# A change to a kernel

A Trainium2 kernel in raw Bass. Each change is traced through the code before it is run; then its result is given, and at the end why.

## The inputs

From the reference program:

~~~python
D_MODEL = 1024
BATCH = 1
SEQ = 256
DEPTH = 2
N_MIXERS = 2
N_META = 16
GDN_HEADS = 8
GDN_HEAD_DIM = 128
GDN_WIDTH = GDN_HEADS * GDN_HEAD_DIM
GDN_CONV = 4
CHUNK = 64
META_PAD = (-N_META) % CHUNK
SC_WIDTH = D_MODEL
SC_CONV = 3
D_FF = 2816
FFN_CONV = 3
N_LAYERS_A = (DEPTH + 1) // 2
N_LAYERS_B = DEPTH // 2
ALPHA = (2.0 * DEPTH) ** 0.25
BETA_INIT = (8.0 * DEPTH) ** -0.25
LN_EPS = 1e-5
RMS_EPS = 1e-6
L2_EPS = 1e-6
DEPTH_2 = 1
FOURIER_GROUPS = 4
FOURIER_WIDTH = D_MODEL // 2
FOURIER_GROUP_DIM = FOURIER_WIDTH // FOURIER_GROUPS
MLA_HEADS = 8
QK_NOPE_DIM = 64
QK_ROPE_DIM = 32
V_HEAD_DIM = (D_MODEL // 2) // MLA_HEADS
Q_LORA_RANK = 384
KV_LORA_RANK = 256
Q_BLOCK = 128
ROPE_THETA = 10000.0
NORM_EPS = 1e-6
N_ADA = 9
W_IN_COLS = FOURIER_WIDTH + Q_LORA_RANK + KV_LORA_RANK + QK_ROPE_DIM + 2 * D_MODEL
SPLIT_1 = FOURIER_WIDTH
SPLIT_2 = SPLIT_1 + Q_LORA_RANK
SPLIT_3 = SPLIT_2 + KV_LORA_RANK
SPLIT_4 = SPLIT_3 + QK_ROPE_DIM
_drawn_inputs = setup_inputs
def setup_inputs(seed=0):
    out = dict(first_inputs(seed))
    for name, value in second_inputs(seed + 1).items():
        if name != "x":
            out[name + "_2"] = value
    return out
def setup_inputs(seed=0):
    import zlib
    import numpy as np
    out = dict(_drawn_inputs(seed))
    spreads = {}
    factors = {'a_norm': 8.0,
     'ada_b_2': 4.644,
     'ffn1_norm_2': 8.0,
     'mix_norm_2': 8.0,
     'q_norm_2': 8.0,
     'w_q_up_2': 8.0,
     'kv_norm_2': 8.0,
     'w_kv_up_2': 4.573,
     'w_mla_out_2': 4.599,
     'ffn2_norm_2': 64.0,
     'final_norm_2': 8.847}
    for name, (base, spread) in spreads.items():
        noise = np.random.default_rng([zlib.crc32(name.encode()), seed]).standard_normal(out[name].shape)
        drawn = base * np.exp(spread * noise) if base else spread * noise
        out[name] = __import__('jax').numpy.asarray(drawn.astype(out[name].dtype))
    for name, factor in factors.items():
        out[name] = (out[name] * factor).astype(out[name].dtype)
    return out
~~~

## The kernel

This version passes the check below. Parts that the changes do not touch are left out, as marked.

~~~python
from contextlib import ExitStack
import numpy as np
import concourse.bass as bass
from concourse import mybir
F32 = mybir.dt.float32
F32R = mybir.dt.float32r
I32 = mybir.dt.int32
ALU = mybir.AluOpType
ACT = mybir.ActivationFunctionType
AX = mybir.AxisListType
P = 128
D = 1024
LINE = 64
ARENA = 1291 * LINE
KT = D // P
SEQ = 256
META = 16
TOK = SEQ + META
D_FF = 2816
FT = D_FF // P
# ... lines 21 to 25 left out
LN_EPS, RMS_EPS, L2_EPS, NORM_EPS = 1e-5, 1e-6, 1e-6, 1e-6
SM_SCALE = 96 ** -0.5
# ... lines 28 to 30 left out
TOP, HALF = LEVELS - 1, P // 2
# ... lines 32 to 62 left out
N_F0 = 260
N_B = 258
N_F1 = 256
SLOTS = 4
SLOT_BLOCKS = FT // 2
# ... lines 68 to 70 left out
        self.name, self.first, self.units, self.blocks = name, first, units, blocks
def plan():
    first, out = 0, []
    for name, units, blocks in [
        ("a_in", 32, KT), ("a_out", 8, KT), ("up0", 2 * FT, KT), ("down0", 16, SLOT_BLOCKS),
        ("b_cx", 16, KT), ("b_gate", 8, KT), ("b_out", 8, KT), ("up1", 2 * FT, KT), ("down1", 16, SLOT_BLOCKS),
        ("up2", 2 * FT, KT), ("down2", 16, SLOT_BLOCKS), ("mix", 48, KT),
        ("up3", 2 * FT, KT), ("down3", 16, SLOT_BLOCKS),
    ]:
# ... lines 80 to 82 left out
PHASES = plan()
PH = {p.name: p for p in PHASES}
# ... lines 85 to 91 stand in the diff
Y_AT = {0: 0, 1: KT, 2: 2 * KT, 3: 3 * KT, 5: 4 * KT, 7: 5 * KT}
N_SH = SEQ + 2
HID_AT = {"up0": 0, "b_gate": FT, "up1": FT + KT, "up2": 2 * FT + KT, "up3": 3 * FT + KT}
SUMS_AT = {0: 0, 1: 7, 2: 14, 3: 21, 4: 28, 5: 36, 6: 43, 7: 51}
LN_AHEAD = 3
IDLE_PRODUCTS = {0: (3, 4), 1: (3, 4), 2: (3, 4), 3: (3, 4), 5: (3, 4), 7: (0, 0)}
SC_REST, SC_REST2, SC_VAR, SC_GUESS, SC_TMP, SC_RSTD = range(320, 344, 4)
LN_PHASES = ("a_out", "down0", "b_out", "down1")
RAW_TILES = {"a_out": 3, "down0": 2, "b_out": 3, "down1": 2}
# ... lines 101 to 103 left out
X_LAT, X_UF, X_GA, X_Q, X_K, X_V, X_GB, X_GC, X_FO, X_MO, X_OUT = 1, 6, 10, 14, 17, 19, 20, 28, 32, 36, 40
RHS_AT = {"x": 0, "gdn": 8, "ln0": 16, "ln1": 24, "ln2": 32, "rms0": 40, "rms1": 48, "rms2": 56}
# ... lines 106 to 113 left out
V_ACONV = _place(24 * 4)
V_FCONV = _place(2 * FT * 3)
V_BCONV = _place(KT * 3)
V_LN = _place(8 * KT)
# ... lines 118 to 121 left out
V_ADAB = _place(9 * KT)
V_NORM = _place(4 * KT)
V_QN = _place(3)
V_KVN = _place(2)
V_INVF = _place(1)
V_SIGN = _place(1)
N_VEC = _at
def build(nc, io):
    ctx = ExitStack()
    with ctx:
        sem = lambda name: ctx.enter_context(nc.semaphore(name))
# ... lines 133 to 136 left out
        def new(name, shape, dt=F32):
            size = int(np.prod(shape[1:])) * 4
            size = (size + LINE - 1) // LINE * LINE
            spot[0] += size
            return at(name, shape, dt, spot[0] - size)
        spot[0] += LINE // 2
        raw = new("raw", [P, SLOTS, SLOT_BLOCKS * P])
        whi = new("whi", [P, SLOTS, SLOT_BLOCKS * P], F32R)
        wlo = new("wlo", [P, SLOTS, SLOT_BLOCKS * P], F32R)
# ... lines 146 to 148 left out
        xb = new("xb", [P, KT, TOK])
        hhi = new("hhi", [P, KT, TOK], F32R)
        hlo_at = spot[0]
        hlo = new("hlo", [P, KT, TOK], F32R)
        sqb = at("sqb", [P, KT, TOK], F32, hlo_at)
        arena = spot[0]
        aboth = new("aboth", [P, 2, FT, TOK], F32R)
        ahi, alo = aboth[:, 0, :, :], aboth[:, 1, :, :]
        cb = new("cb", [P, D])
# ... lines 158 to 163 stand in the diff
        ring = new("ring", [P, 2, D])
        tb = new("tb", [P, 2, TOK])
        ab = new("ab", [P, 2, TOK])
        sb = new("sb", [P, 2, TOK])
        cm = new("cm", [P, N_CONST, P])
        vec = new("vec", [P, N_VEC])
        small = new("small", [P, 512])
# ... lines 171 to 193 left out
        norms = at("norms", [P, P], F32, ring_at + 1024 + TOK * 4)
# ... lines 195 to 230 left out
        ps = [ctx.enter_context(nc.psum_tensor(f"ps{i}", [P, 512], F32)) for i in range(8)]
        raw_loaded = [sem(f"raw_loaded{s}") for s in range(SLOTS)]
        hi_split = sem("hi_split")
        lo_split = sem("lo_split")
        unit_done = sem("unit_done")
        tiles_read = sem("tiles_read")
        ld_x, ld_small, ld_pos, ld_cm, ld_ada = [sem(f"ld_x{j}") for j in range(KT // 2)], sem("ld_small"), sem("ld_pos"), sem("ld_cm"), [sem("ld_ada0"), sem("ld_ada1")]
        ld_c = sem("ld_c")
        ada_done = sem("ada_done")
        rhs_hi, rhs_ready = sem("rhs_hi"), sem("rhs_ready")
        a_tap, a_conv, a_act = sem("a_tap"), sem("a_conv"), sem("a_act")
        f_tap, f_conv, f_gate, hid_hi, hid_ready = sem("f_tap"), sem("f_conv"), sem("f_gate"), sem("hid_hi"), sem("hid_ready")
        mean_mm, xc_ready, sq_ready, var_mm, y_ready, hf_ready = (sem(n) for n in ("mean_mm", "xc_ready", "sq_ready", "var_mm", "y_ready", "hf_ready"))
        sum_ready, guess_ready, eps_ready = sem("sum_ready"), sem("guess_ready"), sem("eps_ready")
        dve_step, act_step = sem("dve_step"), sem("act_step")
        out_ready, out_done = sem("out_ready"), sem("out_done")
        sums = sb[:, 1, :]
        v_ready, sq_sum, rest_col, rest_row, rstd_col, rstd_row = (sem(n) for n in ("v_ready", "sq_sum", "rest_col", "rest_row", "rstd_col", "rstd_row"))
# ... lines 249 to 262 left out
        q_mm, q_read, k_mm, k_read, v_mm, v_read = (sem(n) for n in ("q_mm", "q_read", "k_mm", "k_read", "v_mm", "v_read"))
        rope_ready, s_mm, m_ready2, p_exp, p_ready, t_mm, t_read, o_mm, o_hi, o_ready, gates_ready, lat_v, lat_guess, late_g, late_u = (sem(n) for n in ("rope_ready", "s_mm", "m_ready2", "p_exp", "p_ready", "t_mm", "t_read", "o_mm", "o_hi", "o_ready", "gates_ready", "lat_v", "lat_guess", "late_g", "late_u"))
        ld_dft, ang_ready, cs_ready, y_hi, y_lo = (sem(n) for n in ("ld_dft", "ang_ready", "cs_ready", "y_hi", "y_lo"))
        warm_ready = sem("warm_ready")
# ... lines 267 to 272 stand in the diff
            return x[:].rearrange("p a n -> p (a n)")[:, 0:2 * SEQ]
        def col(i):
            return vec[:, bass.ds(i, 1)]
# ... lines 276 to 288 left out
        def ln_shift(i):
# ... lines 290 to 295 stand in the diff
            return lambda m: small[:, 72 + KT * i + m:73 + KT * i + m]
# ... lines 297 to 312 left out
        def halves_at(bank, n, part=slice(0, P)):
# ... lines 314 to 316 left out
        def split_hi(act, t, s, blocks):
            if not blocks:
                return
            act.wait_ge(raw_loaded[s], t * 16 + 16)
            if not isinstance(t, int) or t:
                act.wait_ge(unit_done, t * SLOTS + (s + 1 - SLOTS))
            nc.scalar.activation(whi[:, s, 0:blocks * P], raw[:, s, 0:blocks * P], ACT.Copy).then_inc(hi_split, 1)
        def split_lo(dve, t, s, blocks):
            if not blocks:
                return
            dve.wait_ge(hi_split, t * SLOTS + (s + 1))
            nc.vector.tensor_tensor(wlo[:, s, 0:blocks * P], raw[:, s, 0:blocks * P],
                                    whi[:, s, 0:blocks * P], ALU.subtract).then_inc(lo_split, 1)
        def steps(eng, phase, body, done=0):
            t0, n = phase.first // SLOTS, phase.units // SLOTS
            after = BLOCKS_AFTER.get(phase.name, 0)
            whole = n if after == phase.blocks else n - 1
            with eng.Fori(done, whole) as i:
                body(i + t0, i, phase.blocks)
            if whole < n:
                body(n - 1 + t0, n - 1, after)
# ... lines 338 to 348 left out
        block = ctx.enter_context(nc.Block())
# ... lines 350 to 395 left out
            pool.wait_ge(tiles_read, SLOTS + PH["up0"].first)
# ... lines 397 to 405 left out
        def _(act):
# ... lines 407 to 604 left out
            def act_before_ln(i, name, n):
                phase = PH[name]
                per = 2 if phase.blocks == SLOT_BLOCKS else 1
                t0, k, after = phase.first // SLOTS, phase.units // SLOTS, BLOCKS_AFTER[name]
                if name != "a_out":
                    mine(nc.scalar.activation(small[:, 314:315], eps_of(LN_EPS), ACT.Abs_reciprocal_sqrt))
                def square(m):
                    act.wait_ge(xc_ready, i * KT + m + 1)
# ... lines 613 to 618 stand in the diff
                        square(KT - 1)
                    split_hi(act, t0 + u // SLOTS + 1, u % SLOTS, phase.blocks if u // SLOTS < k - 1 else after)
                    tiles = (u + 1) // per
# ... lines 622 to 630 left out
            def act_norm(i, n, eps, shift, version=None):
# ... lines 632 to 639 left out
                else:
                    act.wait_ge(var_mm, i + 1)
                    nc.scalar.activation(sc(SC_GUESS, g), first_of(5, g), ACT.Abs_reciprocal_sqrt, bias=eps_of(eps)).then_inc(guess_ready, 1)
# ... lines 643 to 656 stand in the diff
                        if i == 3:
                            nc.scalar.activation(hhi[:, m, 0:n], xb[:, m, 0:n], ACT.Identity, bias=small[:, SHIFT_A + m:SHIFT_A + m + 1],
                                                 scale=a_of(0)(m)).then_inc(rhs_hi, 1)
                        nc.scalar.activation(hf[:, m, 0:n], xb[:, m, 0:n], ACT.Identity, bias=shift(m)).then_inc(hf_ready, 1)
# ... lines 661 to 672 left out
                def body(t, i, blocks, split=0):
                    for p in range(2):
                        s0, s1 = 2 * p, 2 * p + 1
                        j = i * 2 + p
                        if s0 >= split:
                            split_hi(act, t + 1, s0, blocks)
                        act.wait_ge(late_g, j + (LATE_AT[name] + 1))
                        nc.scalar.activation(sb[:, p, 0:SEQ], tb[:, p, 0:SEQ], ACT.Silu, bias=small[:, 302 + p:303 + p]).then_inc(f_gate, 1)
                        if s1 >= split:
                            split_hi(act, t + 1, s1, blocks)
                        act.wait_ge(late_u, j + (LATE_AT[name] + 1))
                        nc.scalar.activation(ahi[:, j, 0:SEQ], ab[:, p, 0:SEQ], ACT.Copy).then_inc(hid_hi, 1)
# ... lines 685 to 687 left out
            def act_down_squares(name, i):
                def body(t, j, blocks):
                    for s in range(0, SLOTS, 2):
                        last = isinstance(j, int) and s == SLOTS - 2
                        split_hi(act, t + 1, s, blocks)
                        if not last:
                            split_hi(act, t + 1, s + 1, blocks)
                        m = j * 2 + s // 2
                        act.wait_ge(tiles_read, t * SLOTS + (SLOTS + s + 2))
                        nc.scalar.activation(sqb[:, m, 0:SEQ], hf[:, m, 0:SEQ], ACT.Square).then_inc(sq_ready, 1)
                        if name == "down2":
                            a_ = 72 + KT + m
                            nc.scalar.activation(rhi[:, m, 0:SEQ], hf[:, m, 0:SEQ], ACT.Copy,
                                                 scale=small[:, a_:a_ + 1] if isinstance(m, int) else small[:, bass.ds(m + (72 + KT), 1)]).then_inc(own_hi, 1)
                        if last:
                            split_hi(act, t + 1, s + 1, blocks)
                mine(nc.scalar.activation(small[:, 314:315], eps_of(RMS_EPS), ACT.Abs_reciprocal_sqrt))
                steps(act, PH[name], body)
            act_before_ln(0, "a_out", N_A)
            act_ln(0, N_A, "ln0")
# ... lines 708 to 726 stand in the diff
            act_hidden("up1", N_F1, V_FCONV + FT * 3)
            act_before_ln(3, "down1", N_F1)
            act_ln(3, N_F1)
# ... lines 730 to 867 left out
        def _(dve):
            mine = Steps(dve, dve_step)
            def step(instruction):
                mine(instruction)
                mine.after()
# ... lines 873 to 1093 left out
            def dve_ada(o, r):
                dve.wait_ge(ld_ada[r], (o // 2) * 16 + 16)
                nc.vector.scalar_tensor_tensor(ring[:, r, :], ring[:, r, :], 1.0, cb[:], ALU.mult, ALU.mult,
                                               accum_out=small[:, bass.ds(o + 440, 1)]).then_inc(ada_done, 1)
            def dve_residual(norm, name, n, off):
                phase = PH[name]
                per = 2 if phase.blocks == SLOT_BLOCKS else 1
                t0, k, after, raw_tiles = phase.first // SLOTS, phase.units // SLOTS, BLOCKS_AFTER[name], RAW_TILES[name]
                shift, squares = tb[:, 0, 0:n], sb[:, 0, 0:n]
                x_of = lambda m: xb[:, m, 0:n]
                h_of = lambda m: hf[:, m, off:off + n]
                def lo_of(u):
                    split_lo(dve, t0 + u // SLOTS + 1, u % SLOTS, phase.blocks if u // SLOTS < k - 1 else after)
                def sum_up(m):
# ... lines 1108 to 1112 left out
                    nc.vector.tensor_tensor(sums[:, 0:n], x_of(0) if m == 1 else sums[:, 0:n], x_of(m), ALU.add).then_inc(sum_ready, 2 if m == 1 else 1)
                def square_up(m):
                    dve.wait_ge(sq_ready, norm * KT + m + 1)
                    if m > 1:
# ... lines 1117 to 1122 stand in the diff
                for m in range(KT):
                    u = (m + 1) * per - 1
                    if m == KT - 1 and per == 2:
                        lo_of(u - 1)
                    dve.wait_ge(unit_done, phase.first + u + 1)
                    bank = ps[(u - per + 1) % SLOTS][:, 0:n]
# ... lines 1129 to 1131 left out
                    if m < raw_tiles and name == "down1":
# ... lines 1133 to 1154 left out
                    for j in range(u - per + 1, u + 1):
                        if per == 1 and m == KT - 3:
                            break
                        lo_of(j)
                        if per == 2 and j == u - 1:
# ... lines 1160 to 1167 stand in the diff
                        if m >= SHIFT_TILES:
                            sum_up(m)
                        for j in range(raw_tiles):
# ... lines 1171 to 1173 left out
                            nc.vector.tensor_tensor(x_of(j), x_of(j), shift, ALU.subtract).then_inc(xc_ready, 1)
                        centre_residual(m + 1)
                    while m >= raw_tiles and squared <= m:
# ... lines 1177 to 1183 stand in the diff
                        s0, s1 = 2 * p, 2 * p + 1
                        j = i * 2 + p
# ... lines 1186 to 1203 left out
                steps(dve, PH[name], body)
            def dve_norm(i, n, src, eps, gain, shift, version=None, dst=None, meanwhile=None, between=None, amid=None):
                g = groups_of(n)
# ... lines 1207 to 1213 stand in the diff
                    dve.wait_ge(rest_col, i + 1)
                    step(nc.vector.tensor_tensor(sc(SC_REST2, g), sc(SC_REST, g), sc(SC_REST, g), ALU.mult))
                    if between:
# ... lines 1217 to 1224 stand in the diff
                    step(nc.vector.tensor_tensor(sc(SC_TMP, g), sc(SC_VAR, g), sc(SC_TMP, g), ALU.mult))
# ... lines 1226 to 1240 stand in the diff
                                                ALU.mult).then_inc(y_ready, 1)
                    return
                for m in range(KT):
                    if i < 4:
                        mine.after(centred[m])
# ... lines 1246 to 1251 stand in the diff
                            amid()
# ... lines 1253 to 1259 stand in the diff
            for i in range(4):
                mine(nc.vector.tensor_scalar(vec[:, V_LN + 2 * i * KT:V_LN + (2 * i + 1) * KT], vec[:, V_LN + 2 * i * KT:V_LN + (2 * i + 1) * KT],
# ... lines 1262 to 1264 left out
            rest_of_splits = dve_residual(0, "a_out", N_A, TOK - N_A)
            dve_ln(0, N_A, "ln0", splits=rest_of_splits)
            dve.wait_ge(c_ready, 1)
# ... lines 1268 to 1283 stand in the diff
                    nc.vector.scalar_tensor_tensor(xb[:, m, 0:N_B], tb[:, p, 1:N_B + 1], col(m * 3 + (V_BCONV + 1)),
                                                   xb[:, m, 0:N_B], ALU.mult, ALU.add).then_inc(f_conv, 1)
# ... lines 1286 to 1293 stand in the diff
                    dve.wait_ge(unit_done, t * SLOTS + (s + 1))
                    nc.vector.tensor_tensor(ab[:, s % 2, 0:N_B], xb[:, m, 0:N_B], ps[s][:, 2:N_F0], ALU.mult).then_inc(tiles_read, 1)
                    split_lo(dve, t + 1, s, blocks)
                    dve.wait_ge(hid_hi, m + (HID_AT["b_gate"] + 1))
# ... lines 1298 to 1323 stand in the diff
                for v in range(u, u + k):
                    nxt = v + SLOTS
                    split_lo(dve, M0 + nxt // SLOTS, nxt % SLOTS, KT)
# ... lines 1327 to 1346 left out
            def add_squares(norm, m):
                dve.wait_ge(sq_ready, m + (norm * KT + 1))
                dve.wait_ge(sum_ready, m + (SUMS_AT[norm]))
                nc.vector.tensor_tensor(sums[:, 0:SEQ], sums[:, 0:SEQ], {4: xb, 6: qt}.get(norm, sqb)[:, m, 0:SEQ], ALU.add).then_inc(sum_ready, 1)
# ... lines 1351 to 1390 left out
            def dve_hidden_late(name, spare=None):
                def body(t, i, blocks, banks=ps, one_split=False):
                    for p in range(2):
# ... lines 1394 to 1411 left out
                        nc.vector.tensor_tensor(alo[:, j, 0:SEQ], ab[:, p, 0:SEQ], ahi[:, j, 0:SEQ], ALU.subtract).then_inc(hid_ready, 1)
                t0 = PH[name].first // SLOTS
# ... lines 1414 to 1429 stand in the diff
                rows, dst = (slice(64, 96), krot[64:96, :]) if u == 0 else (slice(0, P), lat[:, u - X_LAT, :])
                nc.vector.tensor_copy(small[:, 290 + u:291 + u], b_[:, SEQ:SEQ + 1])
                nc.vector.tensor_tensor(dst, b_[rows, 0:SEQ], scale_row[rows, :], ALU.mult).then_inc(mix_scaled, 1)
# ... lines 1433 to 1611 left out
        def _(pe):
            def unit(t, s, blocks, n, rhi, rlo, out=None, first=True, last=True, k0=0, k_wait=None, spare=False):
                pe.wait_ge(lo_split, t * SLOTS + (s + 1))
                if first and not spare:
                    pe.wait_ge(tiles_read, t * SLOTS + (s + 1))
                out = ps[s][:, 0:n] if out is None else out
                for k in range(blocks):
                    if k_wait is not None:
                        k_wait(k)
                    w = slice(k * P, (k + 1) * P)
                    nc.tensor.matmul(out, whi[:, s, w], rhi(k0 + k), start=first and k == 0, stop=False)
                    nc.tensor.matmul(out, whi[:, s, w], rlo(k0 + k), start=False, stop=False)
                    ins = nc.tensor.matmul(out, wlo[:, s, w], rhi(k0 + k), start=False, stop=last and k == blocks - 1)
                ins.then_inc(unit_done, 1)
            def first_step(t, n, version, norm=None, until=SLOTS):
# ... lines 1627 to 1636 left out
                for s in range(ahead):
                    for k in range(KT):
                        if s == 0:
                            pe.wait_ge(rhs_ready, RHS_AT[version] + k + 1)
                        ins = nc.tensor.matmul(ps[s][:, 0:n], whi[:, s, k * P:(k + 1) * P], hlo[:, k, 0:n], start=False, stop=k == KT - 1)
                    ins.then_inc(unit_done, 1)
                for s in range(ahead, until):
# ... lines 1644 to 1650 stand in the diff
                    first_step(t0, n, version, norm)
                done = 1 if version else 0
                if norm == 4:
                    for s in range(SLOTS):
                        unit(t0 + 1, s, KT, n, lambda k: hhi[:, k, 0:n], lambda k: hlo[:, k, 0:n],
                             out=ps[6 + s][:, 0:n] if s < 2 else None, spare=s < 2)
                    done = 2
                with pe.Fori(t0 + done, t0 + phase.units // SLOTS) as t:
                    for s in range(SLOTS):
                        unit(t, s, KT, n, lambda k: hhi[:, k, 0:n], lambda k: hlo[:, k, 0:n])
# ... lines 1661 to 1916 left out
            def down(name, n, norm=None):
# ... lines 1918 to 1946 left out
                if norm in (5, 7):
                    t1 = t0 + PH[name].units // SLOTS - 1
# ... lines 1949 to 1961 left out
                for u in range(PH[name].units):
                    half(t0 + u // SLOTS, u % SLOTS, (lambda k: squares_mm(norm, n) if k == SLOT_BLOCKS - 1 else None) if u == PH[name].units - 1 else None,
# ... lines 1964 to 1970 stand in the diff
            def norm_sums(i, n):
                pe.wait_ge(sq_ready, i * KT + KT)
                columns(5, sqb[:, KT - 1, :], n, False, True).then_inc(var_mm, 1)
# ... lines 1974 to 1978 left out
            def columns(bank, x, n, start, stop):
                for j in range(groups_of(n)):
                    last = nc.tensor.matmul(ps[bank][:, j * P:(j + 1) * P], x[:, group(n, j)], cm[:, C_MEAN, :],
                                            start=start and j == 0, stop=stop and j == groups_of(n) - 1)
                return last
            def row(bank, at_, n, ready, count):
                pe.wait_ge(ready, count)
                for j in range(groups_of(n)):
                    last = nc.tensor.transpose(ps[bank][:, group(n, j)], sc(at_ + j, 1).to_broadcast([P, P]), ident)
                return last
# ... lines 1989 to 1997 left out
            def last_tile_mm(i, n):
# ... lines 1999 to 2004 left out
                else:
# ... lines 2006 to 2009 left out
                    columns(4, xb[:, KT - 1, :], n, False, True).then_inc(mean_mm, 1)
                pe.wait_ge(sq_ready, i * KT + KT)
                columns(5, ab[:, (KT - 1) % 2, :], n, False, True).then_inc(var_mm, 1)
                row(6, SC_REST, n, rest_col, i + 1).then_inc(rest_row, 1)
# ... lines 2014 to 2019 stand in the diff
            for u in range(SLOTS - 1, 2 * SLOTS):
                unit(t0 + u // SLOTS, u % SLOTS, KT, N_A, lambda k: hhi[:, k, 0:N_A], lambda k: hlo[:, k, 0:N_A])
# ... lines 2022 to 2028 stand in the diff
                def k_wait(k):
                    if u == 0:
                        pe.wait_ge(hid_ready, HID_AT["b_gate"] + k + 1)
                return k_wait
# ... lines 2033 to 2135 left out
            for u in range(SLOTS, X_GA + 2):
                if u < 2 * SLOTS:
# ... lines 2138 to 2144 stand in the diff
                    last.then_inc(lat_mm, 1)
            for u in range(X_GA + 2, X_Q):
# ... lines 2147 to 2304 left out
    vec = np.zeros((P, N_VEC), np.float32)
# ... lines 2306 to 2319 left out
    norms = np.stack([a["ffn1_norm_2"][0], a["mix_norm_2"][0], a["ffn2_norm_2"][0], a["final_norm_2"]])
# ... lines 2321 to 2329 left out
    u_f, q_lat, kv_lat, k_rope, gate = np.split(w, [512, 896, 1152, 1184], axis=1)
# ... lines 2331 to 2358 left out
    f["vec"][64:96, V_INVF] = np.tile(inv.astype(np.float32), 2)
# ... lines 2360 to 2374 left out
~~~

## The check

Each version is built for the chip and then run in the instruction-level simulator with its race detector on. The run must end, and the outputs must be finite and agree with the reference within bounds. A version can fail by a data race, a semaphore race, a deadlock, NaN or inf, wrong values, a read of memory that it has not written, or a refusal by the build. The simulator fills memory that was never written with NaN and refuses most reads of bytes that still belong to an earlier tile.

## Change 1, to the kernel above

~~~diff
--- before.py
+++ after.py
@@ -85,7 +85,9 @@
 UNITS = PHASES[-1].first + PHASES[-1].units
 BLOCKS_AFTER = {p.name: q.blocks for p, q in zip(PHASES, PHASES[1:])}
 ADA_OPS = 9 * KT
-ADA_AT = {"up0": 0, "down0": FT, "b_cx": FT + 16, "b_gate": FT + 24, "up1": FT + 28}
+ADA_AT = {"up0": 0, "down0": FT, "b_cx": FT + 6, "b_gate": FT + 10, "up1": FT + 14, "down1": 2 * FT + 14, "up2": 2 * FT + 20}
+ADA_TILES, ADA_STEP = 6, 7
+EARLY_MODS = 7 * KT
 CONV_AT = {"up0": 0, "b_cx": FT, "up1": FT + KT}
 GATE_AT = {"up0": 0, "up1": FT, "up2": 2 * FT, "up3": 3 * FT}
 LATE_AT = {"up2": 0, "up3": FT}
@@ -158,6 +160,8 @@
         rhi = new("rhi", [P, KT, TOK], F32R)
         rlo = new("rlo", [P, KT, TOK], F32R)
         scale_row = new("scale_row", [P, SEQ])
+        rest_sb = new("rest_sb", [P, TOK])
+        root_sb = new("root_sb", [P, TOK])
         assert spot[0] <= arena + ARENA
         spot[0] = arena + ARENA
         ring_at = spot[0]
@@ -267,6 +271,7 @@
         own_hi, own_lo, scale_ready, mix_scaled, mix_shifted = (sem(n) for n in ("own_hi", "own_lo", "scale_ready", "mix_scaled", "mix_shifted"))
         lat_summed = sem("lat_summed")
         dft_hi, u_hi, dft_split, u_split, pf_split = (sem(n) for n in ("dft_hi", "u_hi", "dft_split", "u_split", "pf_split"))
+        pre_hi, pre_lo, rows_copied, cx_scaled = (sem(n) for n in ("pre_hi", "pre_lo", "rows_copied", "cx_scaled"))
         c_ready, b_tap, lo_added = sem("c_ready"), sem("b_tap"), sem("lo_added")
         ogb = at("ogb", [P, HEADS, N_A], F32, arena)
         def wide(x):
@@ -290,6 +295,9 @@
             return lambda m: col(V_LN + (2 * i + 1) * KT + m)
         def ln_gain(i):
             return lambda m: col(V_LN + 2 * i * KT + m)
+        def ln_rows(i):
+            g = V_LN + 2 * i * KT
+            return vec[:, g:g + KT], vec[:, g + KT:g + 2 * KT]
         def shifts(i):
             return small[:, 3 * KT * i:3 * KT * i + KT].unsqueeze(2).to_broadcast([P, KT, 2])
         def a_of(i):
@@ -613,6 +621,12 @@
                     if m >= 2:
                         act.wait_ge(sq_sum, i * (KT - 1) + max(2, m - 1))
                     nc.scalar.activation(ab[:, m % 2, 0:n], xb[:, m, 0:n], ACT.Square).then_inc(sq_ready, 1)
+                    if i == 1:
+                        nc.scalar.activation(rhi[:, m, 0:n], xb[:, m, 0:n], ACT.Copy, scale=ln_gain(1)(m)).then_inc(pre_hi, 1)
+                if i == 1:
+                    act.wait_ge(xc_ready, KT + 1)
+                    nc.scalar.activation(rhi[:, :, n], ln_rows(1)[0], ACT.Copy, scale=-1.0).then_inc(pre_hi, 1)
+                    nc.scalar.activation(rhi[:, :, n + 1], ln_rows(1)[1], ACT.Copy).then_inc(pre_hi, 1)
                 done = 0
                 for u in range(phase.units):
                     if u == phase.units - 1:
@@ -643,14 +657,24 @@
                 if i == 5:
                     act.wait_ge(rstd_row, 5)
                     nc.scalar.activation(scale_row[:, :], ps[7][:, 0:SEQ], ACT.Copy).then_inc(scale_ready, 1)
+                if i == 1:
+                    act.wait_ge(rest_row, 2)
+                    nc.scalar.activation(rest_sb[:, 0:n], ps[6][:, 0:n], ACT.Copy).then_inc(rows_copied, 1)
+                    act.wait_ge(rstd_row, 2)
+                    nc.scalar.activation(root_sb[:, 0:n], ps[7][:, 0:n], ACT.Copy).then_inc(rows_copied, 1)
                 if version:
                     for m in range(KT):
                         if i == 5 and m == KT // 2:
                             split_hi(act, PH["mix"].first // SLOTS + 1, 0, KT)
+                        if i == 1 and m >= KT // 2 and m % 2 == 0:
+                            split_hi(act, PH["b_cx"].first // SLOTS + 1, m // 2 - 2, KT)
                         act.wait_ge(y_ready, Y_AT[i] + m + 1)
                         nc.scalar.activation(hhi[:, m, 0:n], xb[:, m, 0:n], ACT.Identity, bias=shift(m)).then_inc(rhs_hi, 1)
                 if i == 3:
                     nc.scalar.activation(hhi[:, :, SEQ:N_SH], shifts(0), ACT.Copy)
+                if i == 1:
+                    for s in range(2, SLOTS):
+                        split_hi(act, PH["b_cx"].first // SLOTS + 1, s, KT)
                 if i < 4:
                     for m in range(KT):
                         act.wait_ge(y_ready, Y_AT[i] + m + 1)
@@ -708,19 +732,26 @@
             act_hidden("up0", N_F0, V_FCONV)
             act_before_ln(1, "down0", N_F0)
             act_ln(1, N_F0, "ln1")
-            def b_cx(t, i, blocks):
+            def b_cx(t, i, blocks, bank=0, split=0):
                 for p in range(2):
                     act.wait_ge(unit_done, t * SLOTS + (2 * p + 1))
                     act.wait_ge(f_conv, (i * 2 + (p + CONV_AT["b_cx"])) * 2 - 2)
-                    nc.scalar.activation(tb[:, p, 0:N_F0], ps[2 * p][:, 0:N_F0], ACT.Copy).then_inc(f_tap, 1)
-                    split_hi(act, t + 1, 2 * p, blocks)
-                    split_hi(act, t + 1, 2 * p + 1, blocks)
+                    nc.scalar.activation(tb[:, p, 0:N_F0], ps[bank + 2 * p][:, 0:N_F0], ACT.Copy).then_inc(f_tap, 1)
+                    for s in (2 * p, 2 * p + 1):
+                        if s >= split:
+                            split_hi(act, t + 1, s, blocks)
+            T_CX = PH["b_cx"].first // SLOTS
+            for p in range(2):
+                act.wait_ge(cx_scaled, p + 1)
+                nc.scalar.activation(tb[:, p, 0:N_F0], tb[:, p, 0:N_F0], ACT.Identity, bias=small[:, 201 + 4 * p:202 + 4 * p]).then_inc(f_tap, 1)
+                split_hi(act, T_CX + 2, p, KT)
+            b_cx(T_CX + 1, 1, KT, bank=SLOTS, split=2)
             def b_gate(t, i, blocks):
                 for s in range(SLOTS):
                     split_hi(act, t + 1, s, blocks)
                     act.wait_ge(tiles_read, t * SLOTS + (SLOTS + s + 1))
                     nc.scalar.activation(ahi[:, i * SLOTS + s, 0:N_B], ab[:, s % 2, 0:N_B], ACT.Copy).then_inc(hid_hi, 1)
-            steps(act, PH["b_cx"], b_cx)
+            steps(act, PH["b_cx"], b_cx, 2)
             steps(act, PH["b_gate"], b_gate)
             act_before_ln(2, "b_out", N_B)
             act_ln(2, N_B, "ln2")
@@ -1117,6 +1148,15 @@
                         dve.wait_ge(sq_sum, norm * (KT - 1) + m)
                     if m:
                         nc.vector.tensor_tensor(squares, ab[:, 0, 0:n] if m == 1 else squares, ab[:, m % 2, 0:n], ALU.add).then_inc(sq_sum, 2 if m == 1 else 1)
+                    if norm == 1:
+                        if m == 0:
+                            dve.wait_ge(pre_hi, 2)
+                            nc.vector.scalar_tensor_tensor(rlo[:, :, n], ln_rows(1)[0], -1.0, rhi[:, :, n], ALU.mult, ALU.subtract).then_inc(pre_lo, 1)
+                            nc.vector.tensor_tensor(rlo[:, :, n + 1], ln_rows(1)[1], rhi[:, :, n + 1], ALU.subtract).then_inc(pre_lo, 1)
+                        pre_low(m)
+                def pre_low(m):
+                    dve.wait_ge(pre_hi, m + 3)
+                    nc.vector.scalar_tensor_tensor(rlo[:, m, 0:n], x_of(m), ln_gain(1)(m), rhi[:, m, 0:n], ALU.mult, ALU.subtract).then_inc(pre_lo, 1)
                 def centre_residual(m):
                     step(nc.vector.scalar_tensor_tensor(h_of(m), h_of(m), ALPHA, shift, ALU.mult, ALU.subtract))
                 squared = 0
@@ -1160,8 +1200,8 @@
                             while m > raw_tiles and squared < m:
                                 square_up(squared)
                                 squared += 1
-                        if name in ADA_AT:
-                            dve_ada(ADA_AT[name] + j, j % 2)
+                        if name in ADA_AT and j == u and m < ADA_TILES:
+                            dve_ada(ADA_AT[name] + m, m % 2)
                     if m == raw_tiles - 1:
                         dve.wait_ge(mean_mm, 2 * norm + 1)
                         step(nc.vector.tensor_scalar(shift, ps[4][:, 0:n], KT / SHIFT_TILES, None, ALU.mult))
@@ -1177,7 +1217,8 @@
                         square_up(squared)
                         squared += 1
                 nc.vector.memset(small[:, 310:311], 0.0).then_inc(tiles_read, per)
-                return lambda: lo_of(phase.units - 1), (lambda: lo_of(phase.units - 2)) if per == 1 else None
+                between = {1: lambda: pre_low(KT - 1)}.get(norm)
+                return lambda: lo_of(phase.units - 1), (lambda: lo_of(phase.units - 2)) if per == 1 else between
             def dve_hidden(name, n, taps=None):
                 def body(t, i, blocks):
                     for p in range(2):
@@ -1207,7 +1248,8 @@
                 dst = xb if dst is None else dst
                 centred = {}
                 def take_rest(m):
-                    centred[m] = mine(nc.vector.tensor_tensor(xb[:, m, 0:n], xb[:, m, 0:n], ps[6][:, 0:n], ALU.subtract))
+                    rest = rest_sb if i == 1 else ps[6]
+                    centred[m] = mine(nc.vector.tensor_tensor(xb[:, m, 0:n], xb[:, m, 0:n], rest[:, 0:n], ALU.subtract))
                 if i < 4:
                     dve.wait_ge(mean_mm, 2 * i + 2)
                     nc.vector.tensor_copy(sc(SC_REST, g), first_of(4, g)).then_inc(rest_col, 1)
@@ -1217,8 +1259,9 @@
                         between()
                     dve.wait_ge(var_mm, i + 1)
                     nc.vector.scalar_tensor_tensor(sc(SC_VAR, g), first_of(5, g), eps, sc(SC_REST2, g), ALU.add, ALU.subtract).then_inc(v_ready, 1)
-                    dve.wait_ge(rest_row, i + 1)
-                    take_rest(0)
+                    if i != 1:
+                        dve.wait_ge(rest_row, i + 1)
+                        take_rest(0)
                 dve.wait_ge(guess_ready, i + 1)
                 step(nc.vector.tensor_tensor(sc(SC_TMP, g), sc(SC_GUESS, g), sc(SC_GUESS, g), ALU.mult))
                 if i < 4:
@@ -1226,15 +1269,21 @@
                 else:
                     step(nc.vector.scalar_tensor_tensor(sc(SC_TMP, g), first_of(5, g), eps, sc(SC_TMP, g), ALU.add, ALU.mult))
                 nc.vector.scalar_tensor_tensor(sc(SC_RSTD, g), sc(SC_TMP, g), 3.0, sc(SC_GUESS, g), ALU.subtract, ALU.mult).then_inc(rstd_col, 1)
+                if i == 1:
+                    meanwhile()
+                    dve.wait_ge(rows_copied, 1)
+                    take_rest(0)
                 if i < 4:
                     for m in range(1, LN_AHEAD):
                         take_rest(m)
                 if i == 5:
                     meanwhile()
+                if i == 1:
+                    dve.wait_ge(rows_copied, 2)
                 dve.wait_ge(rstd_row, {0: 1, 1: 2, 2: 3, 3: 4, 5: 5, 7: 6}[i])
                 if i == 5:
                     dve.wait_ge(scale_ready, 1)
-                y_ = scale_row[:, :] if i == 5 else ps[7][:, 0:n]
+                y_ = scale_row[:, :] if i == 5 else root_sb[:, 0:n] if i == 1 else ps[7][:, 0:n]
                 if i == 7:
                     for m in range(0, KT, 2):
                         nc.vector.tensor_tensor(dst[:, m:m + 2, :], src[:, m:m + 2, 0:n], y_.unsqueeze(1).to_broadcast([P, 2, n]),
@@ -1246,6 +1295,9 @@
                     nc.vector.scalar_tensor_tensor(dst[:, m, 0:n], src[:, m, 0:n], gain(m), y_, ALU.mult, ALU.mult).then_inc(y_ready, 1)
                     if i < 4 and m + LN_AHEAD < KT:
                         take_rest(m + LN_AHEAD)
+                if i == 1:
+                    for s in range(3):
+                        split_lo(dve, PH["b_cx"].first // SLOTS + 1, s, KT)
                 if version:
                     for m in range(KT):
                         if amid and m == KT // 2:
@@ -1253,7 +1305,9 @@
                         dve.wait_ge(rhs_hi, RHS_AT[version] + m + 1)
                         nc.vector.scalar_tensor_tensor(hlo[:, m, 0:n], xb[:, m, 0:n], shift(m), hhi[:, m, 0:n],
                                                        ALU.add, ALU.subtract).then_inc(rhs_ready, 1)
-                if meanwhile and i != 5:
+                if i == 1:
+                    split_lo(dve, PH["b_cx"].first // SLOTS + 1, 3, KT)
+                elif meanwhile and i != 5:
                     meanwhile()
             def dve_ln(i, n, version=None, splits=None):
                 dve_norm(i, n, xb, LN_EPS, ln_gain(i), ln_shift(i), version, meanwhile=splits[0], between=splits[1])
@@ -1268,16 +1322,30 @@
             dve_hidden("up0", N_F0, V_FCONV)
             rest_of_splits = dve_residual(1, "down0", N_F0, N_A - N_F0)
             dve_ln(1, N_F0, "ln1", splits=rest_of_splits)
-            for j in range(2):
-                dve_ada(ADA_AT["b_cx"] - 2 + j, j)
-            def b_cx(t, i, blocks):
+            T_CX = PH["b_cx"].first // SLOTS
+            def scale_cx(u, dst):
+                dve.wait_ge(unit_done, T_CX * SLOTS + u + 1)
+                step(nc.vector.tensor_copy(small[:, 200 + 2 * u:202 + 2 * u], ps[u][:, N_F0:N_F0 + 2]))
+                step(nc.vector.scalar_tensor_tensor(dst, rest_sb[:, 0:N_F0], small[:, 200 + 2 * u:201 + 2 * u], ps[u][:, 0:N_F0], ALU.mult, ALU.add))
+                return nc.vector.tensor_tensor(dst, dst, root_sb[:, 0:N_F0], ALU.mult)
+            def first_cx(p):
+                scale_cx(2 * p, tb[:, p, 0:N_F0]).then_inc(cx_scaled, 1)
+                step(scale_cx(2 * p + 1, ab[:, p, 0:N_F0]))
+                dve.wait_ge(f_tap, p + CONV_AT["b_cx"] + 1)
+                nc.vector.scalar_tensor_tensor(tb[:, p, 0:N_F0], ab[:, p, 0:N_F0], small[:, 203 + 4 * p:204 + 4 * p], tb[:, p, 0:N_F0],
+                                               ALU.add, ALU.mult).then_inc(tiles_read, 2)
+            def b_cx(t, i, blocks, bank=0, first=None, ada=False, one_split=False):
                 for p in range(2):
                     m = i * 2 + p
                     c = m + CONV_AT["b_cx"]
-                    dve.wait_ge(f_tap, c + 1)
-                    dve.wait_ge(unit_done, t * SLOTS + (2 * p + 2))
-                    nc.vector.tensor_tensor(tb[:, p, 0:N_F0], tb[:, p, 0:N_F0], ps[2 * p + 1][:, 0:N_F0], ALU.mult).then_inc(tiles_read, 2)
-                    split_lo(dve, t + 1, 2 * p, blocks)
+                    if first:
+                        first(p)
+                    else:
+                        dve.wait_ge(f_tap, c + 1)
+                        dve.wait_ge(unit_done, t * SLOTS + (2 * p + 2))
+                        nc.vector.tensor_tensor(tb[:, p, 0:N_F0], tb[:, p, 0:N_F0], ps[bank + 2 * p + 1][:, 0:N_F0], ALU.mult).then_inc(tiles_read, 2)
+                        if not one_split:
+                            split_lo(dve, t + 1, 2 * p, blocks)
                     dve.wait_ge(tiles_read, t * SLOTS + (SLOTS + 2 * p + 2))
                     nc.vector.tensor_scalar(xb[:, m, 0:N_B], tb[:, p, 0:N_B], col(m * 3 + V_BCONV), None, ALU.mult).then_inc(b_tap, 1)
                     dve.wait_ge(b_tap, m + 1)
@@ -1286,8 +1354,16 @@
                     dve.wait_ge(f_conv, c * 2 + 1)
                     nc.vector.scalar_tensor_tensor(xb[:, m, 0:N_B], tb[:, p, 2:N_B + 2], col(m * 3 + (V_BCONV + 2)),
                                                    xb[:, m, 0:N_B], ALU.mult, ALU.add).then_inc(f_conv, 1)
-                    split_lo(dve, t + 1, 2 * p + 1, blocks)
-                    dve_ada(i * 2 + (ADA_AT["b_cx"] + p), p)
+                    if first:
+                        split_lo(dve, t + 2, p, blocks)
+                    elif not one_split:
+                        split_lo(dve, t + 1, 2 * p + 1, blocks)
+                    else:
+                        split_lo(dve, t + 1, 2 + p, blocks)
+                    if ada:
+                        dve_ada(i * 2 + (ADA_AT["b_cx"] - 4 + p), p)
+            def b_cx_and_ada(t, i, blocks):
+                b_cx(t, i, blocks, ada=True)
             def b_gate(t, i, blocks):
                 for s in range(SLOTS):
                     m = i * SLOTS + s
@@ -1298,26 +1374,28 @@
                     nc.vector.tensor_tensor(alo[:, m, 0:N_B], ab[:, s % 2, 0:N_B], ahi[:, m, 0:N_B], ALU.subtract).then_inc(hid_ready, 1)
                     if s % 2:
                         dve_ada(i * 2 + (ADA_AT["b_gate"] + s // 2), s // 2)
-            steps(dve, PH["b_cx"], b_cx)
+            b_cx(T_CX, 0, KT, first=first_cx)
+            b_cx(T_CX + 1, 1, KT, bank=SLOTS, one_split=True)
+            steps(dve, PH["b_cx"], b_cx_and_ada, 2)
             dve.wait_ge(f_conv, (CONV_AT["b_cx"] + KT) * 2)
             steps(dve, PH["b_gate"], b_gate)
             rest_of_splits = dve_residual(2, "b_out", N_B, N_F0 - N_B)
             dve_ln(2, N_B, "ln2", splits=rest_of_splits)
             dve_hidden("up1", N_F1, V_FCONV + FT * 3)
-            dve.wait_ge(ada_done, ADA_OPS)
-            step(nc.vector.tensor_tensor(small[:, 0:72], small[:, 440:512], vec[:, V_ADAB:V_ADAB + 72], ALU.add))
-            for i in range(3):
-                step(nc.vector.scalar_tensor_tensor(small[:, 72 + KT * i:80 + KT * i], small[:, (3 * i + 1) * KT:(3 * i + 2) * KT], 1.0,
-                                                    vec[:, V_NORM + KT * i:V_NORM + KT * (i + 1)], ALU.add, ALU.mult))
+            def modulation(g0, g1, norms, gate):
+                dve.wait_ge(ada_done, g1)
+                step(nc.vector.tensor_tensor(small[:, g0:g1], small[:, 440 + g0:440 + g1], vec[:, V_ADAB + g0:V_ADAB + g1], ALU.add))
+                for i in norms:
+                    step(nc.vector.scalar_tensor_tensor(small[:, 72 + KT * i:80 + KT * i], small[:, (3 * i + 1) * KT:(3 * i + 2) * KT], 1.0,
+                                                        vec[:, V_NORM + KT * i:V_NORM + KT * (i + 1)], ALU.add, ALU.mult))
+                step(nc.vector.tensor_scalar(small[:, gate * KT:(gate + 1) * KT], small[:, gate * KT:(gate + 1) * KT], 0.5, None, ALU.mult))
+            modulation(0, EARLY_MODS, (0, 1), 2)
             mine(nc.vector.tensor_scalar(small[:, 72 + KT:72 + 2 * KT], small[:, 72 + KT:72 + 2 * KT], -0.5, None, ALU.mult))
-            for g in (2, 8):
-                step(nc.vector.tensor_scalar(small[:, g * KT:(g + 1) * KT], small[:, g * KT:(g + 1) * KT], 0.5, None, ALU.mult))
             nc.vector.tensor_tensor(small[:, SHIFT_A:SHIFT_A + KT], small[:, 72:72 + KT], vec[:, V_LN + 7 * KT:V_LN + 8 * KT],
                                     ALU.mult).then_inc(mods_ready, 1)
             dve.wait_ge(mods_ready, 1)
             rest_of_splits = dve_residual(3, "down1", N_F1, N_B - N_F1)
-            dve_norm(3, N_F1, xb, LN_EPS, ln_gain(3), None,
-                     between=lambda: step(nc.vector.memset(sums[:, 0:SEQ], 0.0)))
+            dve_norm(3, N_F1, xb, LN_EPS, ln_gain(3), None)
             MIX = PH["mix"]
             M0 = MIX.first // SLOTS
             def mix_splits(u, k=1):
@@ -1414,16 +1492,29 @@
                 if spare:
                     body(t0, 0, KT, one_split=True)
                     body(t0 + 1, 1, KT, banks=[*spare, ps[2], ps[3]])
-                steps(dve, PH[name], body, 2 if spare else 0)
+                if spare:
+                    with dve.Fori(2, ADA_STEP) as i:
+                        body(i + t0, i, KT)
+                def body_and_ada(t, i, blocks):
+                    body(t, i, blocks)
+                    for p in range(2):
+                        dve_ada(i * 2 + (ADA_AT[name] - 2 * ADA_STEP + p), p)
+                steps(dve, PH[name], body_and_ada if spare else body, ADA_STEP if spare else 0)
             for m in range(KT):
                 dve.wait_ge(hf_ready, 3 * KT + m + 1)
                 low_parts(0, "rms0", m)
             rest_of_splits[0]()
-            for m in range(KT):
-                add_squares(4, m)
+            def add_pairs(to, more, ready):
+                dve.wait_ge(sq_ready, 4 * KT + ready)
+                step(nc.vector.tensor_tensor(xb[:, to:to + 2, 0:SEQ], xb[:, to:to + 2, 0:SEQ], xb[:, more:more + 2, 0:SEQ], ALU.add))
+            add_pairs(0, 2, KT // 2)
+            add_pairs(4, 6, KT)
+            add_pairs(0, 4, KT)
+            nc.vector.tensor_tensor(sums[:, 0:SEQ], xb[:, 0, 0:SEQ], xb[:, 1, 0:SEQ], ALU.add).then_inc(sum_ready, KT)
             split_lo(dve, PH["up2"].first // SLOTS + 1, 0, KT)
             dve_late_norm(4)
             dve_hidden_late("up2", (ps[6], ps[7]))
+            modulation(EARLY_MODS, ADA_OPS, (2,), 8)
             def scale_unit(u):
                 dve.wait_ge(unit_done, MIX.first + u + 1)
                 b_ = ps[u % SLOTS]
@@ -1644,7 +1735,7 @@
                     if s == 2 and norm == 6:
                         pe_norm(norm, SEQ)
                     unit(t, s, KT, n, lambda k: hhi[:, k, 0:n], lambda k: hlo[:, k, 0:n],
-                         k_wait=(lambda k: pe_norm(norm, SEQ) if k == KT - 1 else None) if norm == 4 else None)
+                         k_wait=(lambda k: pe_norm(norm, SEQ) if k == 3 else None) if norm == 4 else None)
             def stream(phase, n, version=None, norm=None):
                 t0 = phase.first // SLOTS
                 if version:
@@ -1964,7 +2055,8 @@
                          last_tile=u >= PH[name].units - 2)
                     if u == SLOTS:
                         shift_mm(norm, n)
-                last_tile_mm(norm, n)
+                if norm != 1:
+                    last_tile_mm(norm, n)
             def pe_norm(i, n):
                 pe.wait_ge(sum_ready, SUMS_AT[i] + KT)
                 nc.tensor.matmul(ps[5][:, 0:n], cm[:, C_MEAN, :], sums[:, 0:n], start=True, stop=True).then_inc(var_mm, 1)
@@ -2014,6 +2106,87 @@
                 keep_busy(IDLE_PRODUCTS[i][0])
                 row(7, SC_RSTD, n, rstd_col, i + 1).then_inc(rstd_row, 1)
                 keep_busy(IDLE_PRODUCTS[i][1])
+            def b_cx_steps(t):
+                n = N_F0 + 2
+                def block(s, w, r, k, bank, cols, start=False, stop=False):
+                    return nc.tensor.matmul(ps[bank][:, 0:cols], w[:, s, k * P:(k + 1) * P], r[:, k, 0:cols], start=start, stop=stop)
+                pe.wait_ge(xc_ready, KT + 1)
+                pe.wait_ge(sum_ready, SUMS_AT[1] + KT - 1)
+                columns(4, sums, N_F0, True, False)
+                for k in range(KT + 2):
+                    if k < KT:
+                        pe.wait_ge(pre_hi, k + 3)
+                        for s in range(2):
+                            if k == 0:
+                                pe.wait_ge(lo_split, t * SLOTS + s + 1)
+                                pe.wait_ge(tiles_read, t * SLOTS + s + 1)
+                            block(s, whi, rhi, k, s, n, start=k == 0)
+                            block(s, wlo, rhi, k, s, n)
+                    if k >= 2:
+                        if k == 2:
+                            pe.wait_ge(hi_split, t * SLOTS + 3)
+                            pe.wait_ge(tiles_read, t * SLOTS + 3)
+                        block(2, whi, rhi, k - 2, 2, n, start=k == 2)
+                    if k == 1:
+                        pe.wait_ge(xc_ready, 2 * KT)
+                        columns(4, xb[:, KT - 1, :], N_F0, False, True).then_inc(mean_mm, 1)
+                    if k == 2:
+                        pe.wait_ge(sq_ready, 2 * KT)
+                        columns(5, ab[:, (KT - 1) % 2, :], N_F0, False, True).then_inc(var_mm, 1)
+                    if k == 4:
+                        row(6, SC_REST, N_F0, rest_col, 2).then_inc(rest_row, 1)
+                    if k == 7:
+                        row(7, SC_RSTD, N_F0, rstd_col, 2).then_inc(rstd_row, 1)
+                for s in range(2):
+                    for k in range(KT):
+                        if s == 0:
+                            pe.wait_ge(pre_lo, k + 3)
+                        last = block(s, whi, rlo, k, s, n, stop=k == KT - 1)
+                    last.then_inc(unit_done, 1)
+                for s in range(2, SLOTS):
+                    if s == 3:
+                        pe.wait_ge(hi_split, t * SLOTS + s + 1)
+                        for k in range(KT):
+                            block(s, whi, rhi, k, s, n, start=k == 0)
+                    for k in range(KT):
+                        block(s, whi, rlo, k, s, n)
+                    pe.wait_ge(lo_split, t * SLOTS + s + 1)
+                    for k in range(KT):
+                        last = block(s, wlo, rhi, k, s, n, stop=k == KT - 1)
+                    last.then_inc(unit_done, 1)
+                t1 = t + 1
+                pe.wait_ge(rows_copied, 2)
+                for s in range(3):
+                    pe.wait_ge(hi_split, t1 * SLOTS + s + 1)
+                for k in range(KT):
+                    pe.wait_ge(rhs_hi, RHS_AT["ln1"] + k + 1)
+                    for s in range(3):
+                        block(s, whi, hhi, k, SLOTS + s, N_F0, start=k == 0)
+                for s in range(3):
+                    pe.wait_ge(lo_split, t1 * SLOTS + s + 1)
+                    for k in range(KT):
+                        block(s, wlo, hhi, k, SLOTS + s, N_F0)
+                for s in range(3):
+                    for k in range(KT):
+                        if s == 0:
+                            pe.wait_ge(rhs_ready, RHS_AT["ln1"] + k + 1)
+                        last = block(s, whi, hlo, k, SLOTS + s, N_F0, stop=k == KT - 1)
+                    last.then_inc(unit_done, 1)
+                for u in range(2 * SLOTS - 1, 3 * SLOTS):
+                    s, bank = u % SLOTS, u if u < 2 * SLOTS else u % SLOTS
+                    pe.wait_ge(hi_split, t * SLOTS + u + 1)
+                    if u >= 2 * SLOTS:
+                        pe.wait_ge(tiles_read, t1 * SLOTS + s + 1)
+                    for k in range(KT):
+                        block(s, whi, hhi, k, bank, N_F0, start=k == 0)
+                    for k in range(KT):
+                        block(s, whi, hlo, k, bank, N_F0)
+                    pe.wait_ge(lo_split, t * SLOTS + u + 1)
+                    for k in range(KT):
+                        last = block(s, wlo, hhi, k, bank, N_F0, stop=k == KT - 1)
+                    last.then_inc(unit_done, 1)
+                for s in range(SLOTS):
+                    unit(t + 3, s, KT, N_F0, lambda k: hhi[:, k, 0:N_F0], lambda k: hlo[:, k, 0:N_F0])
             t0 = PH["a_out"].first // SLOTS
             first_step(t0, N_A, "gdn", until=SLOTS - 1)
             shift_mm(0, N_A)
@@ -2022,7 +2195,7 @@
             last_tile_mm(0, N_A)
             stream(PH["up0"], N_A, "ln0")
             down("down0", N_F0, norm=1)
-            stream(PH["b_cx"], N_F0, "ln1")
+            b_cx_steps(PH["b_cx"].first // SLOTS)
             stream(PH["b_gate"], N_F0)
             t0 = PH["b_out"].first // SLOTS
             def b_out_k(u):
@@ -2138,7 +2311,7 @@
                     low_weights_last(u)
                 else:
                     mix_tile(u, "rms1")
-                if u == X_UF + 1:
+                if u == X_UF + 2:
                     pe.wait_ge(lat_summed, 2)
                     for j in range(2):
                         last = nc.tensor.matmul(ps[4][:, j * SEQ:(j + 1) * SEQ], ones, lsq[:, 3 * j, :], start=True, stop=True)
~~~

### Trace

1. The diff in order.
- Constants: `ADA_AT` is renumbered over down0, b_cx, b_gate, up1, down1 and up2. `ADA_TILES`, `ADA_STEP` and `EARLY_MODS` are new.
- Arena: `rest_sb` and `root_sb`. Semaphores: `pre_hi`, `pre_lo`, `rows_copied`, `cx_scaled`. Helper: `ln_rows`.
- ACT `act_before_ln`: for i == 1, each square also writes `rhi[:, m, 0:n]`. Before the unit loop there is a wait on `xc_ready`, then two column writes into `rhi`.
- ACT `act_norm`: copies of ps[6] and ps[7], and early splits for b_cx step 1.
- ACT b_cx: step 0 from scaled tiles, step 1 on banks 4 to 7.
- DVE `square_up` gains `pre_low`; the `dve_ada` placement changes; `dve_norm` reads the SBUF copies; b_cx is rewritten; `modulation` is split in two; the `sums` memset goes, and `add_pairs` comes in.
- PE: `pe_norm` at k == 3, no `last_tile_mm` for norm 1, new `b_cx_steps`, and the latent sum moves to u == X_UF + 2.

2. Ada numbering. up0 covers 0..21 and down0 covers 22..27 (six tiles). b_cx steps 2 and 3 give `i * 2 + 28 - 4 + p` = 28..31. b_gate gives 32..35, up1 36..57 and down1 58..63. up2 steps 7..10 give `2i + 64 - 14 + p` = 64..71. That is 72 in all, with each parity matching its ring slot. `modulation(0, 56, ...)` runs after up1 has issued op 57, so `ada_done` reaches 56. The late call handles columns 56..71: norm 2 reads 56..63 and gate 8 is 64..71. The numbering holds.

3. Arena space. `aboth` takes 47872 B, `cb` 4096, `rhi` and `rlo` 8704 each, `scale_row` 1024, and the two new rows 1088 each. The sum is 72576 B against 1291 * 64 = 82624, so the assertion holds.

4. Algebra of the early product. Column n of `rhi` plus `rlo` is minus the gain and column n+1 is the shift. `scale_cx` forms (rest * small[200+2u] + ps[u]) * root, and the bias is read from 201+4p for u = 2p and from 203+4p for u = 2p+1. The indices agree, and the stored gain multiplies both the tile term and the rest term, so any factor folded into it is consistent.

5. Placement of the new ACT wait. `act_before_ln` is defined at 12 spaces, its body stands at 16, and the body of `square` stands at 20. The first new `if i == 1:` is at 20, inside `square`. The second, holding `act.wait_ge(xc_ready, KT + 1)`, is at 16, beside `done = 0` and ahead of `for u in range(phase.units)`. So ACT reaches this wait once, before any split of that loop. Can `xc_ready` reach 9 by then?

6. Who raises `xc_ready` to 9? The waits `i * KT + m + 1` show that norm 0 contributes 8. The ninth increment is the first one of norm 1 in `dve_residual(1, "down0", ...)`: `nc.vector.tensor_tensor(x_of(j), x_of(j), shift, ALU.subtract).then_inc(xc_ready, 1)`. It sits under m == raw_tiles - 1 = 1, after `dve.wait_ge(mean_mm, 2 * norm + 1)` = 3.

7. DVE by hand. At m = 0 and per = 2, u = 1, so DVE waits for two units of down0. Then `for j in range(u - per + 1, u + 1)` runs j = 0, 1 and calls `lo_of(0)`, which is `split_lo(dve, t0 + 1, 0, 11)`. Its first act is `dve.wait_ge(hi_split, (t0 + 1) * 4 + 1)`. The break applies only to per == 1.

8. Who raises `hi_split` to (t0+1)*4+1? Each earlier phase splits only to its own t + 1. The last step of up0 therefore ends with down0 step t0, a total of (t0+1)*4. The next increment is `split_hi(act, t0 + u // SLOTS + 1, u % SLOTS, ...)` at u = 0 in the loop of `act_before_ln`, which comes after the wait of step 5. The block count is 11, so it is not skipped.

9. The cycle: ACT waits for `xc_ready` 9. DVE issues that at m = 1 but is held at m = 0 for `hi_split` (t0+1)*4+1. ACT would increment that only after its own wait. Each engine's instruction stream waits in order, so neither wait can be bypassed.

10. PE gives a second route to the same block. `shift_mm` for down0 comes under `if u == SLOTS`, after `half(t0 + 1, 0)`, which consumes slot 0 of the next step. Those weights need the same ACT split. So `mean_mm` 3, which DVE needs before its ninth `xc_ready`, is held too. The body of `half` is left out, but step 7 needs only printed lines.

11. Could the left-out lines 1133 to 1154 raise `xc_ready` earlier? Centring needs `shift`, taken from ps[4] after `mean_mm` 3, and the `square` waits fix eight increments per norm. Other lines that split ahead would break the `t * SLOTS + s + 1` counting of `hi_split`. Neither offers a way out.

12. Remaining places. In norm 4, `add_pairs` waits for `sq_ready` 36 and 40. The final sum increments by 8, from 28 to 36, which is what `pe_norm` wants. The removed memset is harmless there, since `sums` is now written outright. `pe_norm` at k == 3 writes bank 5 and leaves the open group in bank 3 alone. The latent sum at u = 8 depends on left-out DVE lines and stays undecided. In `b_cx_steps`, bank 4 is rewritten only after `xc_ready` 9, hence after the shift was read.

13. Weighing: arithmetic, space and counts hold wherever the lines are printed. The misplaced wait stops ACT at the start of down0 on every schedule, before any b_cx line runs. DVE then stops on `hi_split` and PE on the split weights. The forecast is a deadlock.

Verdict before the run: it deadlocks (chance of passing: 4 in 100).

### Result

The version deadlocked.

~~~text
DeadlockException: Deadlock detected!
simulate(): machine quiescent with 10 timeline(s) still parked — deadlock:
  Core 0: DVE waits for ACT, ACT waits for DVE.
  The program has branches, so an instruction said to be still to come may never run.
  Core 0: DVE is stuck at I-4018 (TensorTensor, kernel.py:336): hi_split (Sem104) is 88 and must be >= 89. ACT I-1619 (Activation, kernel.py:331) would add 1, but comes 3 instructions after I-1615, where ACT is stuck; 143 more instructions would add to it.
  Core 0: ACT is stuck at I-1615 (Activation, kernel.py:628): xc_ready (Sem130) is 8 and must be >= 9. DVE I-4036 (TensorTensor, kernel.py:1214) would add 1, but comes 11 instructions after I-4018, where DVE is stuck; 23 more instructions would add to it.
  Core 0: PL is stuck at I-13401 (FusedRegOps, just before kernel.py:410): ada_done (Sem118) is 22 and must be >= 23. DVE I-4022 (TensorScalarPtr, kernel.py:1127) would add 1, but comes 2 instructions after I-4018, where DVE is stuck; 23 more instructions would add to it.
  Core 0: SP is stuck at I-13346 (FusedRegOps, just before kernel.py:364): lo_split (Sem105) is 88 and must be >= 89. DVE I-4018 (TensorTen
~~~

## Trying a fix

Step 9 found this cycle. With down0 at t0 = 21, hi_split 89 is DVE's wait in lo_of(0) and xc_ready 9 is ACT's wait before the unit loop. The column writes must follow that wait inside square(0), ahead of the third pre_hi.

~~~diff
--- before.py
+++ after.py
@@ -623,9 +623,8 @@
                     nc.scalar.activation(ab[:, m % 2, 0:n], xb[:, m, 0:n], ACT.Square).then_inc(sq_ready, 1)
                     if i == 1:
+                        if m == 0:
+                            nc.scalar.activation(rhi[:, :, n], ln_rows(1)[0], ACT.Copy, scale=-1.0).then_inc(pre_hi, 1)
+                            nc.scalar.activation(rhi[:, :, n + 1], ln_rows(1)[1], ACT.Copy).then_inc(pre_hi, 1)
                         nc.scalar.activation(rhi[:, m, 0:n], xb[:, m, 0:n], ACT.Copy, scale=ln_gain(1)(m)).then_inc(pre_hi, 1)
-                if i == 1:
-                    act.wait_ge(xc_ready, KT + 1)
-                    nc.scalar.activation(rhi[:, :, n], ln_rows(1)[0], ACT.Copy, scale=-1.0).then_inc(pre_hi, 1)
-                    nc.scalar.activation(rhi[:, :, n + 1], ln_rows(1)[1], ACT.Copy).then_inc(pre_hi, 1)
                 done = 0
                 for u in range(phase.units):
~~~

ACT can now split down0 weights before any norm 1 increment of xc_ready. The wait inside square(0) still precedes both columns, and pre_hi keeps its order: 1 and 2 for columns, m + 3 for tile m. No space or total changes. The rewritten b_cx phase and the moved latent sum have never been reached, so a hidden second fault is the main risk; the printed counts favour a pass. Chance of passing: 72 in 100.

The patched version passed the check.

The run confirms that both column writes work behind the wait already in `square(0)`, and that the counts of the rewritten `b_cx` hold in the simulator; the patched version was not run on a chip. The patch cures the fault and gives up no part of the change. "Must" is too strong for the place: the unit loop just ahead of `square(0)`, behind the same wait, would do. No other printed line needs mending.

## Why change 1 failed

Rule, from the code and the message: an engine's stream does not pass an unmet wait, so an increment behind that wait cannot help to meet it. Before the change, the printed `xc_ready` wait of `act_before_ln` stood inside `square`, and no such wait stood ahead of the unit loop with its `split_hi` calls. These are the kernel's own semaphores, so a chip would hang too (not run).

The trace in hindsight. The forecast was right, and by the true cause. Steps 5 to 9 decided it, and they hold.

Step 10's second route passes through the left-out body of `half` and is not named in the printed part of the message, which is cut off. Step 11 argued about left-out lines; the printed 8 and 88 settle that doubt. In step 12, the "open group in bank 3" rests on the left-out value of `ahead`, and the latent sum stayed undecided. The patched version passes with both unchanged, which settles them for the simulator.

To carry over. When work and its wait are hoisted ahead of a loop on one engine, list what that loop increments, and check whether the engine that must meet the hoisted wait first waits for any of it.
